# A change to a kernel

A Trainium2 kernel in Tile. Each change is traced through the code before it is run; then its result is given, and at the end why.

## The inputs

From the reference program:

~~~python
D_MODEL = 2048
BATCH = 1
SEQ = 512
DEPTH = 2
N_MIXERS = 2
N_FOX = (DEPTH + 1) // 2
N_RWKV = DEPTH // 2
FOX_HEAD_DIM = 64
FOX_HEADS = D_MODEL // FOX_HEAD_DIM
Q_BLOCK = 128
RWKV_HEAD_DIM = 64
RWKV_HEADS = D_MODEL // RWKV_HEAD_DIM
DECAY_LORA = max(32, int(round(1.8 * math.sqrt(D_MODEL) / 32)) * 32)
ICLR_LORA = max(32, int(round(1.8 * math.sqrt(D_MODEL) / 32)) * 32)
VRES_LORA = max(32, int(round(1.3 * math.sqrt(D_MODEL) / 32)) * 32)
N_SHIFT_MIX = 6
NORM_EPS = 1e-6
LNX_EPS = 64e-5
kernel_name = "fox_rwkv7_interleaved_adaln_trunk"
_drawn_inputs = setup_inputs
def setup_inputs(seed: int = 0) -> dict:
    key = jax.random.key(seed)
    ks = iter(jax.random.split(key, 40))
    D, H = D_MODEL, FOX_HEADS
    def nrm(shape, scale):
        return jax.random.normal(next(ks), shape, jnp.float32) * scale
    def uni(shape, lo, hi):
        return jax.random.uniform(next(ks), shape, jnp.float32, minval=lo, maxval=hi)
    return {
        "x": nrm((BATCH, SEQ, D), 1.0),
        "c": nrm((BATCH, D), 1.0),
        "norm_w": 1.0 + nrm((DEPTH, D), 0.02),
        "w_mod": nrm((DEPTH, D, 3 * D), D ** -0.5),
        "b_mod": nrm((DEPTH, 3 * D), 0.02),
        "fox_w_in": nrm((N_FOX, D, 4 * D + H), D ** -0.5),
        "fox_b_f": uni((N_FOX, H), 1.0, 4.0),
        "fox_q_norm_w": 1.0 + nrm((N_FOX, FOX_HEAD_DIM), 0.02),
        "fox_k_norm_w": 1.0 + nrm((N_FOX, FOX_HEAD_DIM), 0.02),
        "fox_w_out": nrm((N_FOX, D, D), D ** -0.5),
        "rwkv_mu": uni((N_RWKV, N_SHIFT_MIX, D), 0.0, 1.0),
        "rwkv_w_in": nrm((N_RWKV, 4, D, D), D ** -0.5),
        "rwkv_w0": uni((N_RWKV, D), -6.0, -1.0),
        "rwkv_w1": nrm((N_RWKV, D, DECAY_LORA), D ** -0.5),
        "rwkv_w2": nrm((N_RWKV, DECAY_LORA, D), 0.5 * DECAY_LORA ** -0.5),
        "rwkv_a0": nrm((N_RWKV, D), 0.1),
        "rwkv_a1": nrm((N_RWKV, D, ICLR_LORA), D ** -0.5),
        "rwkv_a2": nrm((N_RWKV, ICLR_LORA, D), 0.5 * ICLR_LORA ** -0.5),
        "rwkv_v0": nrm((N_RWKV, D), 0.1),
        "rwkv_v1": nrm((N_RWKV, D, VRES_LORA), D ** -0.5),
        "rwkv_v2": nrm((N_RWKV, VRES_LORA, D), 0.5 * VRES_LORA ** -0.5),
        "rwkv_k_k": 0.85 + nrm((N_RWKV, D), 0.02),
        "rwkv_k_a": 1.0 + nrm((N_RWKV, D), 0.02),
        "rwkv_r_k": nrm((N_RWKV, RWKV_HEADS, RWKV_HEAD_DIM), 0.1),
        "rwkv_lnx_w": 1.0 + nrm((N_RWKV, D), 0.02),
        "rwkv_lnx_b": nrm((N_RWKV, D), 0.02),
        "rwkv_w_out": nrm((N_RWKV, D, D), D ** -0.5),
    }
def setup_inputs(seed=0):
    import zlib
    import numpy as np
    out = dict(_drawn_inputs(seed))
    spreads = {}
    factors = {'norm_w': 3.114,
     'fox_q_norm_w': 8.0,
     'fox_k_norm_w': 8.0,
     'rwkv_a0': 3.169,
     'rwkv_v0': 2.924,
     'rwkv_lnx_w': 40.631,
     'rwkv_lnx_b': 39.123,
     'rwkv_k_k': 4.902,
     'rwkv_k_a': 2.676}
    for name, (base, spread) in spreads.items():
        noise = np.random.default_rng([zlib.crc32(name.encode()), seed]).standard_normal(out[name].shape)
        drawn = base * np.exp(spread * noise) if base else spread * noise
        out[name] = __import__('jax').numpy.asarray(drawn.astype(out[name].dtype))
    for name, factor in factors.items():
        out[name] = (out[name] * factor).astype(out[name].dtype)
    return out
~~~

## The kernel

This version passes the check below. Parts that the changes do not touch are left out, as marked.

~~~python
from contextlib import ExitStack, contextmanager
from heapq import heappop, heappush
import numpy as np
import concourse.bass as bass
import concourse.tile as tile
from concourse import mybir
from concourse.masks import make_identity
F = mybir.dt.float32
R = mybir.dt.float32r
AF = mybir.ActivationFunctionType
OP = mybir.AluOpType
AX = mybir.AxisListType
PSUM = bass.MemoryType.PSUM
DRAM = bass.MemoryType.DRAM
P = 128
T = 512
D = 2048
KT = D // P
WK = 4
H = 32
DH = 64
C = 64
NCH = T // C
LW, LA_, LV = 96, 96, 64
NS0 = 32 + 5 * P
NS1 = 6 * P
NL = LW + LA_ + LV
EDEC = float(np.exp(-0.5))
LN2 = float(np.log(2.0))
V_NW, V_BM, V_MU = 0, 2, 8
V_W0, V_A0, V_V0, V_KK, V_KA, V_RK, V_LW, V_LB = 14, 15, 16, 17, 18, 19, 20, 21
NV = 22
def wtiles(w):
    n = w.shape[1] // P
    return np.ascontiguousarray(w.reshape(KT, P, n, P).transpose(2, 1, 0, 3))
def lay(x, c, norm_w, w_mod, b_mod, fox_w_in, fox_b_f, fox_q_norm_w, fox_k_norm_w,
# ... lines 37 to 61 left out
    o["qkw"] = ac(np.stack([np.tile(fox_q_norm_w[0], 2), np.tile(fox_k_norm_w[0], 2)], 1))
# ... lines 63 to 65 left out
    def __init__(self, tc, engine):
        self.tc, self.engine, self.on, self.last, self.clock = tc, engine, False, None, None
    def __getattr__(self, name):
        f = getattr(self.engine, name)
        def issue(*a, **k):
            with ExitStack() as s:
                if self.on and self.last is not None:
                    s.enter_context(self.tc.issue_after(self.last.ins))
                self.last = f(*a, **k)
            if self.clock and name in ("matmul", "transpose"):
                o, n = a[0], 1
                for d in o.shape[1:]:
                    n *= d
                self.clock.t += (1 if a[2].dtype == R else 4) * n * o.shape[0] / P / 2400
            return self.last
        return issue
    @contextmanager
    def behind(self):
        on, self.on = self.on, True
        yield
        self.on = on
class Flow:
    def __init__(self):
        self.t, self.n, self.heap = 0, 0, []
    def start(self, at, task):
        self.n += 1
        heappush(self.heap, (at, self.n, task))
    def run(self):
        while self.heap and self.heap[0][0] <= self.t:
            at, _, task = heappop(self.heap)
            d = next(task, None)
            if d is not None:
                self.start(max(at, self.t - 0.8) + d, task)
    def drain(self):
        while self.heap:
            self.t = max(self.t, self.heap[0][0])
            self.run()
def body(ctx, tc, a, out, dbg=None, stop=0):
    nc = tc.nc
    pe, act, dve, pool, sp = (InOrder(tc, e) for e in (nc.tensor, nc.scalar, nc.vector,
                                                       nc.gpsimd, nc.sync))
    dbg = dbg or {}
    cp = ctx.enter_context(tc.tile_pool(name="cp", bufs=1))
    wp = ctx.enter_context(tc.tile_pool(name="wp", bufs=4))
# ... lines 110 to 112 left out
    def act_pool(name, bufs):
        ast.close()
        cur["a"] = ast.enter_context(tc.tile_pool(name=name, bufs=bufs, side="right",
                                                   reuse_waits="tile"))
    pst = ExitStack()
    ctx.callback(pst.close)
    def psum(name, **tags):
        pst.close()
        cur["p"] = pst.enter_context(tc.tile_pool(name=name, bufs=1, space=PSUM,
                                                  reuse_waits="tile"))
        cur["t"] = tags
        assert sum(tags.values()) <= 8
    dr = ctx.enter_context(tc.tile_pool(name="dr", bufs=1, space=DRAM))
    def bank(tag, bufs=None):
        return cur["p"].tile([P, T], F, tag=tag, bufs=cur["t"][tag], name=tag)
    vecs = cp.tile([P, NV, KT], F, name="vecs")
    sp.dma_start(vecs, a["vecs"])
    qkw = cp.tile([P, 2], F, name="qkw")
    sp.dma_start(qkw, a["qkw"])
    bf = cp.tile([32, 1], F, name="bf")
    sp.dma_start(bf, a["bf"])
    ident = cp.tile([P, P], F, name="ident")
    make_identity(nc, ident)
    blk = cp.tile([P, P], F, name="blk")
# ... lines 137 to 139 left out
    onesD = cp.tile([P, P], F, name="onesD")
    pool.memset(onesD, 1.0 / D)
    eps = cp.tile([P, 1], F, name="eps")
    pool.memset(eps, 1e-6)
    one = cp.tile([P, 1], F, name="one")
    pool.memset(one, 1.0)
    qwn = cp.tile([P, 1], F, name="qwn")
    pool.tensor_scalar(qwn, qkw[:, 0:1], DH ** -0.5, None, op0=OP.mult)
    bsc = cp.tile([P, 2, KT], F, name="bsc")
    for l in range(2):
        pool.tensor_scalar(bsc[:, l, :], vecs[:, V_BM + 3 * l + 1, :], 1.0, None, op0=OP.add)
    mraw = cp.tile([P, 6, 2 * KT], F, name="mraw")
    shift = cp.tile([P, 2, KT], F, name="shift")
    scale = cp.tile([P, 2, KT], F, name="scale")
    gate = cp.tile([P, 2, KT], F, name="gate")
    lneps = cp.tile([P, 1], F, name="lneps")
    pool.memset(lneps, 64e-5)
    nfloor = cp.tile([P, 1], F, name="nfloor")
    pool.memset(nfloor, -2.0 ** 26 * 1e-24 / DH)
    floor = cp.tile([P, 1], F, name="floor")
    pool.memset(floor, 2.0 ** 26 * 1e-24 / DH)
    oka = cp.tile([P, KT], F, name="oka")
    pool.tensor_scalar(oka, vecs[:, V_KA, :], -1.0, 1.0, op0=OP.mult, op1=OP.add)
    lnb = cp.tile([P, 1], F, name="lnb")
    pool.memset(lnb, 10.0 * LN2)
    center = cp.tile([P, P], F, name="center")
    pool.tensor_tensor(out=center, in0=ident, in1=blk, op=OP.subtract)
    blkr = cp.tile([P, P], R, name="blkr")
    act.activation(blkr, blk, AF.Copy)
    centerr = cp.tile([P, P], R, name="centerr")
    act.activation(centerr, center, AF.Copy)
    vfT = dr.tile([KT, P, T], F, name="vfT")
    x1d = dr.tile([KT, P, T], F, name="x1d")
    qrow = dr.tile([4, H, T], F, name="qrow")
    krow = dr.tile([4, H, T], F, name="krow")
    h1d = dr.tile([KT, P, T + 1], F, name="h1d")
    atd = dr.tile([KT, P, NCH, C], F, name="atd")
    bkd = dr.tile([KT, P, 2, NCH, C], F, name="bkd")
    qtd = dr.tile([KT, P, NCH, C], F, name="qtd")
    mld = dr.tile([4, P, 32, 32], F, name="mld")
    qld = dr.tile([4, P, 32, 32], F, name="qld")
    kTd = dr.tile([KT, P, T], F, name="kTd")
    ipd = dr.tile([KT, P, T], F, name="ipd")
    aad = dr.tile([KT, P, T], F, name="aad")
    svd = dr.tile([KT, P, T], F, name="svd")
    rTd = dr.tile([KT, P, T], F, name="rTd")
    vvd = dr.tile([KT, P, T], F, name="vvd")
    vtd = dr.tile([KT, T, P], F, name="vtd")
    ypd = dr.tile([KT, P, T], F, name="ypd")
    gd = dr.tile([KT, P, T], F, name="gd")
    mxd = dr.tile([3, KT, P, T], F, name="mxd")
    ogd = dr.tile([KT, P, T], F, name="ogd")
    zrd = dr.tile([KT, P, T], F, name="zrd")
    def act_hi(hi, src):
        act.activation(hi, src, AF.Copy)
    def split(hi, lo, src):
        act_hi(hi, src)
        dve.tensor_tensor(out=lo, in0=src, in1=hi, op=OP.subtract)
    def new_act(k):
        hi = cur["a"].tile([P, T], R, tag="hi", name="hi")
        lo = cur["a"].tile([P, T], R, tag="lo", name="lo")
        return hi, lo
    def wload(src, nk, m, tag="", pool_=None, bufs=None):
        q = pool_ or wp
        raw = q.tile([P, nk, m], F, tag="raw" + tag, name="raw", bufs=bufs or (3 if q is wp else None))
        sp.dma_start(raw, src)
        hi = q.tile([P, nk, m], R, tag="whi" + tag, name="whi", bufs=bufs)
        lo = q.tile([P, nk, m], R, tag="wlo" + tag, name="wlo", bufs=bufs)
        split(hi, lo, raw)
        return hi, lo
    def mm3(o, w, k, x, first, last, m0=0, m1=P):
        wh, wl = w
        xh, xl = x
        pe.matmul(o, wh[:, k, m0:m1], xh, start=first, stop=False)
        pe.matmul(o, wl[:, k, m0:m1], xh, start=False, stop=False)
        pe.matmul(o, wh[:, k, m0:m1], xl, start=False, stop=last)
    def proj(src, A):
        o = bank("pj")
        for h in range(0, KT, WK):
            w = wload(src[:, h:h + WK, :], WK, P)
            for k in range(WK):
                mm3(o, w, k, A[h + k], h + k == 0, h + k == KT - 1)
        return o
    mdone = set()
    def mod_unit(mp, cb, l, part, t):
        for h in range(2):
            s = slice(h * D // 2, (h + 1) * D // 2)
            w = mp.tile([P, D // 2], F, tag="wm", name="wm", bufs=3)
# ... lines 228 to 241 left out
    def silu_c(mp):
        cb = mp.tile([P, D], F, name="cb", bufs=1)
        sp.dma_start(cb, a["c"].broadcast_to([P, D]))
        i = act.activation(cb, cb, AF.Silu)
        return cb, i
    def table(name, after):
        with tc.issue_after(after.ins):
            i = act.preload_act_table_set(name)
        return tc.issue_after(i.ins)
    def rstd_of(q, src, e, ev, tag, refine=True, bufs=None):
        r = q.tile([P, T], F, tag=tag, name=tag, bufs=bufs)
        act.activation(r, src, AF.Ln, bias=e)
        act.activation(r, r, AF.Exp, scale=-0.5)
        if refine:
            u = q.tile([P, T], F, tag=tag + "u", name=tag + "u", bufs=1)
            dve.scalar_tensor_tensor(out=u, in0=src, scalar=ev, in1=r, op0=OP.add, op1=OP.mult)
            dve.scalar_tensor_tensor(out=u, in0=u, scalar=-0.5, in1=r, op0=OP.mult, op1=OP.mult)
            dve.scalar_tensor_tensor(out=r, in0=u, scalar=1.5, in1=r, op0=OP.add, op1=OP.mult)
        return r
    def load(q, src, tag, shape=(P, T), bufs=None):
        t = q.tile(list(shape), F, tag=tag, name=tag, bufs=bufs)
        sp.dma_start(t, src)
        return t
    freed, pos = set(), [0]
    def backbone(fl, tiles, at, ready, ends, lead=6):
        units = [(i, k) for i, t in enumerate(tiles) for k in range(t[4] if len(t) > 4 else 0, KT)]
        parts = [tiles[i][0][:, k:k + WK, :] for i, k in units[::WK]]
        ws = {}
        def fetch(i):
            raw = wp.tile([P, WK, P], F, tag="raw", name="raw", bufs=3)
            sp.dma_start(raw, parts[i])
            yield 3.5
            while ws and max(ws) < i - 1:
                yield 0.2
            hi = wp.tile([P, WK, P], R, tag="whi", name="whi")
            lo = wp.tile([P, WK, P], R, tag="wlo", name="wlo")
            act_hi(hi, raw)
            yield 1
            dve.tensor_tensor(out=lo, in0=raw, in1=hi, op=OP.subtract)
            ws[i] = hi, lo
        def ending(task, i):
            yield from task
            freed.add(i)
        for i in range(3):
            for _ in fetch(i):
                pass
        for i in range(3, len(parts)):
            at.setdefault(WK * (i - 3), []).append(fetch(i))
        for u, (i, k) in enumerate(units):
            src, acts, done, j = tiles[i][:4]
            first = u == 0 or units[u - 1][0] != i
            while first and i > 1 and i - 2 not in freed:
                fl.t += 0.2
                fl.run()
            if first:
                o = bank("pj")
                at.setdefault(u + max(0, KT - k - lead), []).append(ending(done(j, o, i), i))
            pos[0] = u
            for t in at.pop(u, ()):
                fl.start(fl.t, t)
            fl.run()
            while (id(acts), k) not in ready or u // WK not in ws:
                fl.t += 0.2
                fl.run()
            mm3(o, ws[u // WK], k % WK, acts[k], first, k == KT - 1)
            if k == KT - 1:
                ends.add(i)
    NZ = 9
    A = []
    act_pool("ap0", 16)
    psum("ps0", pj=2, ss=1, S=2, tr=2, pv=1)
    with ExitStack() as s0:
        lq = s0.enter_context(tc.tile_pool(name="lq", bufs=2, reuse_waits="tile"))
# ... lines 315 to 317 left out
        zq = zst.enter_context(tc.tile_pool(name="zs", bufs=1, side="right", reuse_waits="tile"))
        cbp = cst.enter_context(tc.tile_pool(name="cb", bufs=1, side="right", reuse_waits="tile"))
        zs = [zq.tile([P, T], F, name=f"zs{i}") for i in range(NZ)]
        with tc.tile_pool(name="st0", bufs=2, reuse_waits="tile") as q:
            xs = []
            for k in range(KT):
                x = q.tile([P, T], F, tag=f"r{k}", name=f"x{k}", bufs=1)
                sp.dma_start(x, a["xT"][k])
                xs.append(x)
            acc = q.tile([P, T], F, name="acc", bufs=1)
            act.activation(acc, xs[0], AF.Square)
            for k in range(1, KT):
                sq = q.tile([P, T], F, tag="sq", name="sq")
# ... lines 331 to 339 left out
            for k in range(KT):
# ... lines 341 to 344 left out
                xn = q.tile([P, T], F, tag="xn", name="xn")
# ... lines 346 to 355 left out
                for j in range(NZ):
# ... lines 357 to 362 left out
                    else:
                        z = q.tile([P, T], F, tag="zt", name="zt")
                        act.activation(z, o, AF.Copy)
                        pool.tensor_tensor(out=zs[j], in0=zs[j], in1=z, op=OP.add)
        fl = Flow()
        freed.clear()
        ends, cut, lock, sdone, odone, gdone, ready = (set() for _ in range(7))
# ... lines 370 to 372 left out
        q = sq0.enter_context(tc.tile_pool(name="at", bufs=2, reuse_waits="tile"))
        cmask = q.tile([P, T], F, name="cmask", bufs=1)
# ... lines 375 to 377 left out
        def until(i):
            while i is not None and i not in ends:
                yield 0.2
        def norm(j, i, o, e):
# ... lines 382 to 385 left out
            sq = q.tile([P, T], F, tag="sq", name="sq", bufs=1)
            act.activation(sq, o, AF.Square)
            yield 0.6
            h = q.tile([P, T], R, tag="sqh", name="h", bufs=1)
            l = q.tile([P, T], R, tag="sql", name="l", bufs=1)
# ... lines 391 to 398 left out
            r = q.tile([P, T], F, tag="rs", name="rs", bufs=1)
# ... lines 400 to 402 left out
            u = q.tile([P, T], F, tag="rsu", name="rsu", bufs=1)
# ... lines 404 to 407 left out
            t = q.tile([P, T], F, tag="t", name="t")
# ... lines 409 to 414 left out
        HS = (slice(0, 64), slice(64, 128))
        OFF = [0, 1, 3, 6]
        def gates(fp):
            u, e, lf = (q.tile([P, T], F, tag="Sm", name=n, bufs=3)[0:32] for n in "uel")
# ... lines 419 to 426 left out
            on, cum = (q.tile([P, T], F, tag=f"pT{i}0", name="on", bufs=1)[0:32]
# ... lines 428 to 432 left out
            for i, (sg, row, r0) in enumerate(((1.0, qrow, 2), (-1.0, krow, 0))):
                hr = q.tile([P, T], R, tag=f"k1{i}", name="cr", bufs=1)[0:32]
                pr = q.tile([P, 10 * P], F, tag="pr", name="cs")
# ... lines 436 to 445 left out
        def score(qk, pr, i):
# ... lines 447 to 449 left out
            S = bank("S")
# ... lines 451 to 453 left out
            Sm = q.tile([P, T], F, tag="Sm", name="Sm", bufs=3)
            mx = q.tile([P, 3], F, tag="mx", name="mx", bufs=6)
# ... lines 456 to 463 left out
            rc = q.tile([P, 1], F, tag="rc", name="rc", bufs=4)
            dve.reciprocal(rc, mx[:, 2:3])
            pool.tensor_scalar(pi, pi, rc, 1.0, op0=OP.mult, op1=OP.mult)
        def pair(j):
# ... lines 468 to 470 left out
            qs, ks = (q.tile([68, 2, T], R, tag=n + "2", name=n + "2", bufs=1) for n in "qk")
# ... lines 472 to 474 left out
            for h in range(2):
                s, t = HS[h], HS[1 - h]
                q1, k1 = (q.tile([P, T], R, tag=f"{n}1{h}", name=n + "1", bufs=1)
# ... lines 478 to 493 left out
            for h in range(2):
                prs.append(q.tile([P, 10 * P], F, tag="pr", name="pr"))
# ... lines 496 to 503 left out
            for h in range(2):
                ts = []
                for b in range(4):
# ... lines 507 to 512 left out
                    t = q.tile([P, m], F, tag=f"pT{h}{b}", name="pT", bufs=1)
# ... lines 514 to 528 left out
            t = lq.tile([P, T], F, tag="og", name="og")
# ... lines 530 to 533 left out
        def values(j, o, e):
            yield from until(e)
            vT = q.tile([P, T], F, tag="vT", name="vT", bufs=1)
# ... lines 537 to 543 left out
            v = q.tile([P, 4, P], F, tag="vt", name="vt")
# ... lines 545 to 547 left out
        def first():
            t = lq.tile([P, T], F, tag="z", name="k0")
            act.activation(t, st[2], AF.Copy)
            fl.start(fl.t, norm(0, 0, st[1], None))
            fl.start(fl.t + 0.4, gates(st[0]))
            yield 4
            fl.start(fl.t, norm(0, 1, t, None))
            fl.start(fl.t, values(0, st[3], None))
            yield 4
            fl.start(fl.t, norm(1, 0, st[4], None))
            yield 3
            fl.start(fl.t, norm(1, 1, st[5], None))
        def zfin(j, o, e):
            yield from until(e)
            z = q.tile([P, T], F, tag="zt", name="zt", bufs=2)
            act.activation(z, o, AF.Copy)
            yield 0.6
            pool.tensor_tensor(out=zs[j], in0=zs[j], in1=z, op=OP.add)
            yield 1.5
            sp.dma_start(zrd[j], zs[j])
        def mods(us):
            for u in us:
                fl.start(fl.t, mod_unit(q, cb, *u))
                yield MOD
        def zed(j, o, e):
            z = lq.tile([P, T], F, tag="z", name="z")
# ... lines 574 to 605 left out
        def gatings():
# ... lines 607 to 612 left out
            xp.append(s0.enter_context(tc.tile_pool(name="x1", bufs=1)))
            gz.append(gst.enter_context(tc.tile_pool(name="gz", bufs=1, reuse_waits="tile")))
            for j in range(KT - 2):
                while j not in zdone:
                    yield 0.2
                fl.start(fl.t, gate0(j))
                yield G0
        def halve(k, g):
            G.append(new_act(k))
            act_hi(G[k][0], g)
            yield 0.6
            dve.tensor_tensor(out=G[k][1], in0=g, in1=G[k][0], op=OP.subtract)
            ready.add((id(G), k))
        def gated_act(k):
            while k not in gdone:
                yield 0.2
            yield from halve(k, gs[k])
        def output(j, o, e):
            xr = load(lq, a["xT"][j], "z")
            yield from until(e)
            x = xp[0].tile([P, T], F, name=f"x1{j}")
            dve.scalar_tensor_tensor(out=x, in0=o, scalar=gate[:, 0, j:j + 1], in1=xr,
                                     op0=OP.mult, op1=OP.add)
            sp.dma_start(x1d[j], x)
            x1.append(x)
            if j == 0:
                act.preload_act_table_set("natural_log_exp_and_others")
                acc.append(xp[0].tile([P, T], F, name="acc"))
                act.activation(acc[0], x, AF.Square)
            else:
                sq = lq.tile([P, T], F, tag="og", name="sq")
                act.activation(sq, x, AF.Square)
                if j == KT - 1:
                    acc.append(sq)
                    return
                pool.tensor_tensor(out=acc[0], in0=acc[0], in1=sq, op=OP.add)
        SCORE, MOD, G0 = 2.0, 8.5, 2
        G, x1, acc, xp, gz = [], [], [], [], []
        free = {"g0": 4}
        gs = {}
# ... lines 653 to 659 left out
        fl.start(0, mods([(0, 2, t) for t in range(KT)] + [(1, 1, t) for t in range(KT)] +
                         [(1, 0, t) for t in range(KT)] + [(1, 2, t) for t in range(KT)]))
        fl.start(0, gatings())
        tiles = [(a["wz"][j], A, zfin, j, KT - WK) for j in range(NZ)]
        tiles.append((a["wv"][1], A, values, 1))
        for j in range(2, KT):
            for i, w in enumerate(("wq", "wk")):
                tiles.append((a[w][j], A, lambda j, o, e, i=i: norm(j, i, o, e), j))
            tiles.append((a["wv"][j], A, values, j))
        tiles += [(a["wz"][j], A, zed, j) for j in range(NZ, KT)]
        at = {}
        nu = KT * len(tiles) - NZ * (KT - WK)
        for k in range(KT - 2):
            at.setdefault(nu - 16 + k, []).append(gated_act(k))
        ready |= {(id(A), k) for k in range(KT)}
        tiles += [(a["wo0"][j], G, output, j) for j in range(KT)]
        backbone(fl, tiles, at, ready, ends)
        fl.drain()
        gst.close()
        for e in (pe, dve, act):
            e.on = False
        ss = bank("ss")
        for i, t in enumerate(acc):
            pe.matmul(ss, onesD, t, start=i == 0, stop=i == 1)
        r1 = xp[0]
# ... lines 685 to 689 left out
        A = []
        ks = [bank(t) for t in ("pj", "pj", "x", "x", "S", "S")]
        with tc.tile_pool(name="st1", bufs=2, reuse_waits="tile") as q:
            for k in range(KT):
                xn = q.tile([P, T], F, tag="xn", name="xn")
                dve.scalar_tensor_tensor(out=xn, in0=x1[k], scalar=scale[:, 1, k:k + 1],
                                         in1=rstd1, op0=OP.mult, op1=OP.mult)
                hp = q.tile([P, T + 1], F, tag="hp", name="hp")
# ... lines 698 to 702 left out
                d = q.tile([P, T], F, tag="d", name="d")
                dve.tensor_tensor(out=d, in0=hp[:, 0:T], in1=hp[:, 1:], op=OP.subtract)
                m = q.tile([P, T], F, tag="m", name="m")
# ... lines 706 to 708 left out
                for i, n in ((1, 0), (2, 5)):
                    m = q.tile([P, T], F, tag=f"m{n}", name="m")
                    act.activation(m, d, AF.Copy, scale=vecs[:, V_MU + n, k:k + 1])
                    pool.tensor_tensor(out=m, in0=m, in1=hp[:, 1:], op=OP.add)
                    sp.dma_start(mxd[i, k], m)
                for i, o in enumerate(ks):
                    mm3(o, w, 0, A[k], k == 0, k == KT - 1, i * P, (i + 1) * P)
    def col(v, j):
        return vecs[:, v, j:j + 1]
    def c3(t):
        return t.rearrange("p (c t) -> p c t", c=NCH)
    fl = Flow()
    NK = KT - len(ks)
    UR = NK * KT
    UV = UR + KT * KT
    UZ = UV + KT * KT
    UO = UZ + KT * KT
    mq = ctx.enter_context(tc.tile_pool(name="mq", bufs=2, reuse_waits="tile"))
    pools = ExitStack()
    ctx.callback(pools.close)
    q = pools.enter_context(tc.tile_pool(name="kq", bufs=2, reuse_waits="tile"))
    rms = []
    tables = ExitStack()
    ctx.callback(tables.close)
    tab = set()
    ends, ups, vd, qd, rd, yd, zd = (set() for _ in range(7))
    def until(i):
        while i not in ends:
            yield 0.2
    NHP = 5
    free = {"m": NHP, "eN": 1, "bk": 1, "B": 1, "gab": 12, "qt": 5, "half": 4, "prk": 2, "sv": 1}
    rings = {"S": {}, "x": {}}
    def need(tag):
        r = rings[tag]
        while len(r) > 1 and r[len(r) - 2] > fl.t:
            yield 0.2
        r[len(r)] = 1e9
        return len(r) - 1
    def read(tag, n):
        rings[tag][n] = fl.t + 0.7
    def means(q, w, x, th, tl):
        hi = q.tile([P, T], R, tag=th, name="mhi")
        lo = q.tile([P, T], R, tag=tl, name="mlo")
        act_hi(hi, x)
        yield 0.6
        dve.tensor_tensor(out=lo, in0=x, in1=hi, op=OP.subtract)
        yield 1.8
        n = yield from need("S")
        ss = bank("S")
        pe.matmul(ss, w, hi, start=True, stop=False)
        pe.matmul(ss, w, lo, start=False, stop=True)
        return ss, n
    def take(tag):
        while not free[tag]:
            yield 0.2
        free[tag] -= 1
    def mixed(i, to, k):
        yield from take("m")
        while (i, k) not in premixed:
            yield 0.2
        m = load(mq, mxd[i, k], "hp", bufs=NHP)
        yield 2
        while len(to) < k or pos[0] < (UV, UR, UZ)[i] - 16 + k:
            yield 0.2
        to.append(new_act(k))
        act_hi(to[k][0], m)
        yield 0.5
        dve.tensor_tensor(out=to[k][1], in0=m, in1=to[k][0], op=OP.subtract)
        ready.add((id(to), k))
        free["m"] += 1
    premixed = {(i, k) for i in (1, 2) for k in range(KT)}
    def keep(j, o):
        t = mq.tile([P, T], F, tag="z", name="kt")
        act.activation(t, o, AF.Copy)
        yield 1.5
        sp.dma_start(kTd[j], t)
    lspan = ((0, LW), (LW, LW + LA_), (LW + LA_, NL))
    lb, la = [], []
    def lora_k(q, k):
        if k == 0:
            lb.extend(bank(t) for t in "SSy")
        hp = load(mq, h1d[k], "hp", (P, T + 1), bufs=NHP)
        raw = load(q, a["lora"][k], "rawl", (P, NL))
        yield 4
        wh = q.tile([P, 1, NL], R, tag="whl", name="whl")
        wl = q.tile([P, 1, NL], R, tag="wll", name="wll")
        act_hi(wh[:, 0], raw)
        ns = (1, 4, 3)
        ms = [q.tile([P, T], F, tag=f"m{n}", name="m", bufs=1 + (n == 3)) for n in ns]
        d = q.tile([P, T], F, tag="d", name="d")
        pool.tensor_tensor(out=d, in0=hp[:, 0:T], in1=hp[:, 1:], op=OP.subtract)
        ts = [tuple(q.tile([P, T], R, tag=f"m{x}{n}", name="m" + x) for x in "hl") for n in ns]
# ... lines 801 to 823 left out
    def lora_act(q):
        for o, (m0, m1), fn, nm in zip(lb, lspan, (AF.Tanh, AF.Copy, AF.Copy), "wav"):
            t = q.tile([m1 - m0, T], F, tag="t", name="t", bufs=1)
            act.activation(t, o[0:m1 - m0], fn)
            h = q.tile([m1 - m0, T], R, tag=nm + "h", name=nm + "h", bufs=1)
            l = q.tile([m1 - m0, T], R, tag=nm + "l", name=nm + "l", bufs=1)
            split(h, l, t)
            la.append((h, l))
    uw = {}
    def lora_w(q, g, n):
        nm, rows = (("w2", LW), ("a2", LA_), ("v2", LV))[n]
        raw = load(q, a[nm][:, g * T:(g + 1) * T], "w2r", (rows, T), bufs=3)
        wh = q.tile([rows, T], R, tag="w2h", name="w2h", bufs=6)
        wl = q.tile([rows, T], R, tag="w2l", name="w2l", bufs=6)
        yield 5
        act_hi(wh, raw)
        yield 1.2
        dve.tensor_tensor(out=wl, in0=raw, in1=wh, op=OP.subtract)
        yield 1.2
        uw[g, n] = wh, wl
    def lora_up(q, j, n):
        while (j // 4, n) not in uw:
            yield 0.2
        v = (V_W0, V_A0, V_V0)[n]
# ... lines 848 to 853 left out
        t = q.tile([P, T], F, tag="sig", name="sig", bufs=3)
        yield 0.7
        i = act.activation(t, o, AF.Sigmoid, bias=col(v, j))
        if n == 0:
            yield 0.8
            ip = q.tile([P, T], F, tag="ip", name="ip")
# ... lines 860 to 867 left out
    def values(j, o, e):
# ... lines 869 to 872 left out
        sv = load(vq, svd[j], "sv", bufs=1)
# ... lines 874 to 887 left out
        vt = vq.tile([P, 4, P], F, tag="vt", name="vt", bufs=1)
# ... lines 889 to 895 left out
    def keys(q, j):
# ... lines 897 to 900 left out
        sq = q.tile([P, T], F, tag="sq", name="sq")
        act.activation(sq, kt, AF.Square, scale=col(V_KK, j))
        eI = eIs[0]
# ... lines 904 to 908 left out
        t = q.tile([P, T], F, tag="t", name="t")
# ... lines 910 to 913 left out
        eN = q.tile([P, NCH, C], F, tag="eN", name="eN")
        act.activation(eN, c3(ip), AF.Exp, scale=EDEC)
        yield 2
        kk = q.tile([P, NCH, C], F, tag="kk", name="kk")
        dve.scalar_tensor_tensor(out=kk, in0=c3(kt), scalar=col(V_KK, j), in1=c3(t),
                                 op0=OP.mult, op1=OP.mult)
        at = q.tile([P, NCH, C], F, tag="at", name="at", bufs=2)
# ... lines 921 to 925 left out
        bk = q.tile([P, 2, NCH, C], F, tag="bk", name="bk")
# ... lines 927 to 934 left out
        dve.tensor_tensor(out=bk[:, 1], in0=kk, in1=eN, op=OP.mult)
        free["eN"] += 1
        yield 1
        sp.dma_start(atd[j], at)
        sp.dma_start(bkd[j], bk)
        yield from take("gab")
        gab = q.tile([P, 2, 4, C], F, tag="gab", name="gab", bufs=12)
        for h in range(2):
            s = slice(64 * h, 64 * h + 64)
            n = yield from need("S")
            g = bank("S")
            for c in range(4):
                pe.matmul(g[:, c * P:(c + 1) * P],
                          bk[s, 0, 2 * c:2 * c + 2].rearrange("p c t -> p (c t)"),
                          at[s, 2 * c:2 * c + 2].rearrange("p c t -> p (c t)"),
                          start=True, stop=True)
            yield 0.7
# ... lines 952 to 971 left out
    def invert(q, grp):
        yield 3
        m = q.tile([P, 32, 32], F, tag="lane", name="lane", bufs=2)
        sp.dma_start(m, mld[grp])
        for s in range(1, 31):
            n = 31 - s
            t = q.tile([P, s, n], F, tag="lt", name="lt")
# ... lines 979 to 990 left out
    def inverse(q, j):
# ... lines 992 to 995 left out
        RS = (slice(0, 32), slice(32, 64)), (slice(64, 96), slice(96, 128))
# ... lines 997 to 1002 left out
        t11 = q.tile([P, NCH, 32], F, tag="t11", name="t11", bufs=2)
# ... lines 1004 to 1007 left out
        us = q.tile([P, NCH, 32], F, tag="us", name="us", bufs=2)
# ... lines 1009 to 1038 left out
    HS = (slice(0, 64), slice(64, 128))
    OS = (slice(64, 128), slice(0, 64))
    QP, GP, staged = [], [], {}
    HC = NCH // 2
    def stage(q, j):
        eI = q.tile([P, NCH, C + 1], F, tag="eI", name="eI", bufs=2)
        rt = load(q, rTd[j], "rt", bufs=2)
        bk = q.tile([P, NCH, 2, C], F, tag="bk", name="bk", bufs=2)
# ... lines 1047 to 1051 left out
        dec = q.tile([P, NCH], F, tag="dec", name="dec", bufs=3)
        yield from take("prk")
        prk = q.tile([P, NCH, C], F, tag="prk", name="prk", bufs=2)
        sp.dma_start(prk, ipd[j].rearrange("p (c t) -> p c t", c=NCH))
        rv = c3(rt)
        for cc in range(2):
            yield from take("half")
            cs = slice(HC * cc, HC * cc + HC)
            L, SV = ([q.tile([P, HC] + w, F, tag=f"{n}{h}", name=f"{n}{h}", bufs=4)
# ... lines 1061 to 1079 left out
    def stage_half(q, j, cc, L, SV, qp, gp, bk, eI, rv, dec, prk):
# ... lines 1081 to 1122 left out
        for h in range(2):
# ... lines 1124 to 1130 left out
            t = q.tile([P, HC, C], F, tag=f"tok{h}", name="tok", bufs=4)
# ... lines 1132 to 1142 left out
        bv = q.tile([P, T], F, tag="bv", name="bv", bufs=2)
# ... lines 1144 to 1149 left out
    def hop():
        n = fl.t // HOP
        while fl.t // HOP == n:
            yield 0.1
    def chain(q, j):
        active.add(j)
        y = bank("y")
        for c in range(NCH):
# ... lines 1158 to 1170 left out
            xs = q.tile([P, C], F, tag="xs", name="xs", bufs=4)
# ... lines 1172 to 1202 left out
        ys = q.tile([P, T], F, tag="ys", name="ys")
# ... lines 1204 to 1206 left out
        while j not in staged:
# ... lines 1208 to 1211 left out
        dc = q.tile([P, T], F, tag="ys", name="dc")
        sq = q.tile([P, T], F, tag="sq", name="sq", bufs=2)
# ... lines 1214 to 1234 left out
    def recept(j, o, e):
        yield from until(e)
        t = mq.tile([P, T], F, tag="z", name="r")
        act.activation(t, o, AF.Copy)
        yield 1.5
        sp.dma_start(rTd[j], t)
        rd.add(j)
    def gated(j, o, e):
        yield from until(e)
        z = mq.tile([P, T], F, tag="z", name="z")
# ... lines 1245 to 1247 left out
        while j not in yd:
# ... lines 1249 to 1257 left out
        else:
            while len(G) < j:
                yield 0.2
            yield from halve(j, z)
    def halve(k, g):
        G.append(new_act(k))
        act_hi(G[k][0], g)
        yield 0.6
        dve.tensor_tensor(out=G[k][1], in0=g, in1=G[k][0], op=OP.subtract)
        ready.add((id(G), k))
    def gated_act(k):
        while k not in zd:
            yield 0.2
        g = load(mq, gd[k], "hp", bufs=NHP)
        yield 3
        yield from halve(k, g)
    def output(j, o, e):
        x = load(mq, x1d[j], "m", bufs=2)
        yield from until(e)
        dve.scalar_tensor_tensor(out=x, in0=o, scalar=gate[:, 1, j:j + 1], in1=x,
                                 op0=OP.mult, op1=OP.add)
        sp.dma_start(out[j], x)
    def kept(j, o, e):
        yield from until(e)
        yield from keep(j, o)
    STW = 5
    DG, DINV = (3,), 25
    HOP = 2.15
    INV, KEY = 50, 9.8
    def side(q):
# ... lines 1288 to 1296 left out
        q = pools.enter_context(tc.tile_pool(name="uq", bufs=2, reuse_waits="tile"))
        for n in range(3):
            fl.start(fl.t, lora_w(q, 0, n))
        rmask = q.tile([P, NCH, C], F, name="rmask", bufs=1)
# ... lines 1301 to 1304 left out
        yield 2
        for j in range(KT):
            for n in range(3):
                if j % 4 == 0 and j < KT - 4:
                    fl.start(fl.t, lora_w(q, j // 4 + 1, n))
                fl.start(fl.t, lora_up(q, j, n))
                yield 0.8
        while len(ups) < 3 * KT:
            yield 0.2
        yield 3
        pools.close()
        kp = pools.enter_context(tc.tile_pool(name="kp", bufs=1, reuse_waits="tile"))
        eIs.append(kp.tile([P, NCH, C + 1], F, name="eI"))
        for i in range(5):
            qts.append(kp.tile([P, NCH, C], F, name=f"qt{i}"))
# ... lines 1320 to 1331 left out
        rk = pools.enter_context(tc.tile_pool(name="rk", bufs=1, reuse_waits="tile"))
        vqs.append(rk)
        for i in range(4):
            QP.append([rk.tile([P, HC, C], F, name=f"QP{i}{h}") for h in range(2)])
            GP.append([rk.tile([P, HC, C], F, name=f"GP{i}{h}") for h in range(2)])
# ... lines 1337 to 1339 left out
        def stages():
            for j in range(KT):
                while j not in rd:
                    yield 0.2
                yield from stage(rk, j)
        fl.start(fl.t, stages())
        due = 0
        for j in range(KT):
# ... lines 1348 to 1352 left out
            if "v" in dbg:
                print("chain", j, fl.t, len(ends))
            fl.start(fl.t, chain(rk, j))
            yield 0.1
    vqs = []
    fl.start(0, side(q))
    Av, Ar, Az, G = [], [], [], []
    ready = {(id(A), k) for k in range(KT)}
    at = {}
    for k in range(KT):
        for i, (u, to) in enumerate(((UV, Av), (UR, Ar), (UZ, Az))):
            at.setdefault(u - 22 + k, []).append(mixed(i, to, k))
        if k < KT - 2:
            at.setdefault(UO - 17 + k, []).append(gated_act(k))
    tiles = [(a["wk1"][j], A, kept, j) for j in range(KT - NK, KT)]
    tiles += [(a["wr"][j], Ar, recept, j) for j in range(KT)]
    tiles += [(a["wv1"][j], Av, values, j) for j in range(KT)]
    tiles += [(a["wz1"][j], Az, gated, j) for j in range(KT)]
    tiles += [(a["wo1"][j], G, output, j) for j in range(KT)]
    for e in (pe, dve, act):
        e.on = True
    pe.clock = fl
    freed.clear()
    backbone(fl, tiles, at, ready, ends)
    fl.drain()
def build(nc, arrays, dbg=(), stop=0):
    a = {k: nc.dram_tensor("in_" + k, v.shape, mybir.dt.from_np(v.dtype),
                           kind="ExternalInput").ap() for k, v in arrays.items()}
    out = nc.dram_tensor("out_0_dram", (KT, P, T), F, kind="ExternalOutput").ap()
    d = {k: nc.dram_tensor("dbg_" + k, s, F, kind="ExternalOutput").ap() for k, s in dbg}
    with tile.TileContext(nc) as tc, ExitStack() as ctx:
        body(ctx, tc, a, out, d, stop)
    return out
def kernel(**inputs):
    import concourse.bacc as bacc
    from concourse.bass_utils import run_bass_kernel_spmd
    arrays = lay(**{k: np.asarray(v) for k, v in inputs.items()})
    nc = bacc.Bacc("TRN2", target_bir_lowering=False, num_devices=1)
    build(nc, arrays)
    r = run_bass_kernel_spmd(nc, [{"in_" + k: v for k, v in arrays.items()}], core_ids=[0])
    o = r.results[0]["out_0_dram"]
    return np.ascontiguousarray(o.reshape(D, T).T)[None]
~~~

## The check

Each version is built for the chip and then run in the instruction-level simulator with its race detector on. The run must end, and the outputs must be finite and agree with the reference within bounds. A version can fail by a data race, a semaphore race, a deadlock, NaN or inf, wrong values, a read of memory that it has not written, or a refusal by the build. The simulator fills memory that was never written with NaN and refuses most reads of bytes that still belong to an earlier tile. Tile gives a tile its slot at its first write; tiles of one tag take their slots in the order in which the code first writes them, while other ready work may be reordered; a deadlock over slots is found when the kernel is built.

## Change 1, to the kernel above

~~~diff
--- before.py
+++ after.py
@@ -262,48 +262,68 @@
         t = q.tile(list(shape), F, tag=tag, name=tag, bufs=bufs)
         sp.dma_start(t, src)
         return t
-    freed, pos = set(), [0]
-    def backbone(fl, tiles, at, ready, ends, lead=6):
-        units = [(i, k) for i, t in enumerate(tiles) for k in range(t[4] if len(t) > 4 else 0, KT)]
-        parts = [tiles[i][0][:, k:k + WK, :] for i, k in units[::WK]]
-        ws = {}
-        def fetch(i):
+    freed, spent = set(), set()
+    PLEAD = 4
+    def backbone(fl, tiles, at, ready, ends, pairs=(), lead=6):
+        units, i = [], 0
+        while i < len(tiles):
+            us = [[(n, k) for k in range(t[4] if len(t) > 4 else 0, KT)]
+                  for n, t in enumerate(tiles[i:i + 1 + (i in pairs)], i)]
+            units += us[0][:PLEAD] if len(us) > 1 else us[0]
+            for u, v in zip(us[0][PLEAD:], us[1] if len(us) > 1 else ()):
+                units += [u, v]
+            if len(us) > 1:
+                units += us[1][KT - PLEAD:]
+            i += len(us)
+        starts = {}
+        for i, k in units:
+            starts.setdefault((i, k // WK), (i, k))
+        parts = list(starts)
+        ws, used = {}, set()
+        def fetch(n):
+            i, h = parts[n]
             raw = wp.tile([P, WK, P], F, tag="raw", name="raw", bufs=3)
-            sp.dma_start(raw, parts[i])
+            sp.dma_start(raw, tiles[i][0][:, h * WK:h * WK + WK, :])
             yield 3.5
-            while ws and max(ws) < i - 1:
+            while n and parts[n - 1] not in ws or n > 3 and parts[n - 4] not in used:
                 yield 0.2
             hi = wp.tile([P, WK, P], R, tag="whi", name="whi")
             lo = wp.tile([P, WK, P], R, tag="wlo", name="wlo")
             act_hi(hi, raw)
             yield 1
             dve.tensor_tensor(out=lo, in0=raw, in1=hi, op=OP.subtract)
-            ws[i] = hi, lo
+            ws[parts[n]] = hi, lo
         def ending(task, i):
             yield from task
             freed.add(i)
-        for i in range(3):
-            for _ in fetch(i):
+        for n in range(3):
+            for _ in fetch(n):
                 pass
-        for i in range(3, len(parts)):
-            at.setdefault(WK * (i - 3), []).append(fetch(i))
-        for u, (i, k) in enumerate(units):
+        for n in range(3, len(parts)):
+            at.setdefault(starts[parts[n - 3]], []).append(fetch(n))
+        last = {id(t[1]): i for i, t in enumerate(tiles)}
+        banks, seen = {}, set()
+        for i, k in units:
             src, acts, done, j = tiles[i][:4]
-            first = u == 0 or units[u - 1][0] != i
+            first = i not in seen
             while first and i > 1 and i - 2 not in freed:
                 fl.t += 0.2
                 fl.run()
             if first:
-                o = bank("pj")
-                at.setdefault(u + max(0, KT - k - lead), []).append(ending(done(j, o, i), i))
-            pos[0] = u
-            for t in at.pop(u, ()):
+                seen.add(i)
+                banks[i] = bank("pj")
+                at.setdefault((i, max(k, KT - lead)), []).append(ending(done(j, banks[i], i), i))
+            for t in at.pop((i, k), ()):
                 fl.start(fl.t, t)
             fl.run()
-            while (id(acts), k) not in ready or u // WK not in ws:
+            while (id(acts), k) not in ready or (i, k // WK) not in ws:
                 fl.t += 0.2
                 fl.run()
-            mm3(o, ws[u // WK], k % WK, acts[k], first, k == KT - 1)
+            mm3(banks[i], ws[i, k // WK], k % WK, acts[k], first, k == KT - 1)
+            if k % WK == WK - 1:
+                used.add((i, k // WK))
+            if last[id(acts)] == i:
+                spent.add((id(acts), k))
             if k == KT - 1:
                 ends.add(i)
     NZ = 9
@@ -623,10 +643,12 @@
             yield 0.6
             dve.tensor_tensor(out=G[k][1], in0=g, in1=G[k][0], op=OP.subtract)
             ready.add((id(G), k))
-        def gated_act(k):
-            while k not in gdone:
-                yield 0.2
-            yield from halve(k, gs[k])
+        def gathering():
+            for k in range(KT - 2):
+                while k not in gdone or (id(A), k) not in spent:
+                    yield 0.1
+                fl.start(fl.t, halve(k, gs[k]))
+                yield 0.3
         def output(j, o, e):
             xr = load(lq, a["xT"][j], "z")
             yield from until(e)
@@ -668,12 +690,11 @@
             tiles.append((a["wv"][j], A, values, j))
         tiles += [(a["wz"][j], A, zed, j) for j in range(NZ, KT)]
         at = {}
-        nu = KT * len(tiles) - NZ * (KT - WK)
-        for k in range(KT - 2):
-            at.setdefault(nu - 16 + k, []).append(gated_act(k))
+        n = len(tiles)
+        at[n - 2, 0] = [gathering()]
         ready |= {(id(A), k) for k in range(KT)}
         tiles += [(a["wo0"][j], G, output, j) for j in range(KT)]
-        backbone(fl, tiles, at, ready, ends)
+        backbone(fl, tiles, at, ready, ends, {n - 2, n} if 1 else ())
         fl.drain()
         gst.close()
         for e in (pe, dve, act):
@@ -719,10 +740,6 @@
         return t.rearrange("p (c t) -> p c t", c=NCH)
     fl = Flow()
     NK = KT - len(ks)
-    UR = NK * KT
-    UV = UR + KT * KT
-    UZ = UV + KT * KT
-    UO = UZ + KT * KT
     mq = ctx.enter_context(tc.tile_pool(name="mq", bufs=2, reuse_waits="tile"))
     pools = ExitStack()
     ctx.callback(pools.close)
@@ -762,20 +779,23 @@
         while not free[tag]:
             yield 0.2
         free[tag] -= 1
-    def mixed(i, to, k):
-        yield from take("m")
-        while (i, k) not in premixed:
-            yield 0.2
-        m = load(mq, mxd[i, k], "hp", bufs=NHP)
-        yield 2
-        while len(to) < k or pos[0] < (UV, UR, UZ)[i] - 16 + k:
-            yield 0.2
+    def mixed(i, to, old, k, m):
+        while len(to) < k or k and (id(old), k - 1) not in spent:
+            yield 0.1
         to.append(new_act(k))
         act_hi(to[k][0], m)
         yield 0.5
-        dve.tensor_tensor(out=to[k][1], in0=m, in1=to[k][0], op=OP.subtract)
+        e = pool if (k + 1) % (2, 2, 99)[i] == 0 else dve
+        e.tensor_tensor(out=to[k][1], in0=m, in1=to[k][0], op=OP.subtract)
         ready.add((id(to), k))
         free["m"] += 1
+    def mixing(i, to, old):
+        for k in range(KT):
+            while (i, k) not in premixed:
+                yield 0.2
+            yield from take("m")
+            fl.start(fl.t + 2, mixed(i, to, old, k, load(mq, mxd[i, k], "hp", bufs=NHP)))
+            yield 0.1
     premixed = {(i, k) for i in (1, 2) for k in range(KT)}
     def keep(j, o):
         t = mq.tile([P, T], F, tag="z", name="kt")
@@ -835,7 +855,7 @@
         raw = load(q, a[nm][:, g * T:(g + 1) * T], "w2r", (rows, T), bufs=3)
         wh = q.tile([rows, T], R, tag="w2h", name="w2h", bufs=6)
         wl = q.tile([rows, T], R, tag="w2l", name="w2l", bufs=6)
-        yield 5
+        yield 6.5
         act_hi(wh, raw)
         yield 1.2
         dve.tensor_tensor(out=wl, in0=raw, in1=wh, op=OP.subtract)
@@ -937,6 +957,7 @@
         yield 1
         sp.dma_start(atd[j], at)
         sp.dma_start(bkd[j], bk)
+        yield 1.5
         yield from take("gab")
         gab = q.tile([P, 2, 4, C], F, tag="gab", name="gab", bufs=12)
         for h in range(2):
@@ -1265,12 +1286,18 @@
         yield 0.6
         dve.tensor_tensor(out=G[k][1], in0=g, in1=G[k][0], op=OP.subtract)
         ready.add((id(G), k))
-    def gated_act(k):
-        while k not in zd:
-            yield 0.2
-        g = load(mq, gd[k], "hp", bufs=NHP)
-        yield 3
+    def gated_act(k, g):
+        while len(G) < k or k and (id(Az), k - 1) not in spent:
+            yield 0.1
         yield from halve(k, g)
+        free["m"] += 1
+    def gathering():
+        for k in range(KT - 2):
+            while k not in zd:
+                yield 0.2
+            yield from take("m")
+            fl.start(fl.t + 2.5, gated_act(k, load(mq, gd[k], "hp", bufs=NHP)))
+            yield 0.1
     def output(j, o, e):
         x = load(mq, x1d[j], "m", bufs=2)
         yield from until(e)
@@ -1302,7 +1329,7 @@
         pool.memset(rmask[:, :, 0:1], 0.0)
         rms.append(rmask)
         lora_act(q)
-        yield 2
+        yield 3.5
         for j in range(KT):
             for n in range(3):
                 if j % 4 == 0 and j < KT - 4:
@@ -1359,11 +1386,6 @@
     Av, Ar, Az, G = [], [], [], []
     ready = {(id(A), k) for k in range(KT)}
     at = {}
-    for k in range(KT):
-        for i, (u, to) in enumerate(((UV, Av), (UR, Ar), (UZ, Az))):
-            at.setdefault(u - 22 + k, []).append(mixed(i, to, k))
-        if k < KT - 2:
-            at.setdefault(UO - 17 + k, []).append(gated_act(k))
     tiles = [(a["wk1"][j], A, kept, j) for j in range(KT - NK, KT)]
     tiles += [(a["wr"][j], Ar, recept, j) for j in range(KT)]
     tiles += [(a["wv1"][j], Av, values, j) for j in range(KT)]
@@ -1373,7 +1395,11 @@
         e.on = True
     pe.clock = fl
     freed.clear()
-    backbone(fl, tiles, at, ready, ends)
+    n0, n1, n2, n3 = NK, NK + KT, NK + 2 * KT, NK + 3 * KT
+    for n, task in ((n0, mixing(1, Ar, A)), (n1, mixing(0, Av, Ar)), (n2, mixing(2, Az, Av)),
+                    (n3, gathering())):
+        at[n - 2, 0] = [task]
+    backbone(fl, tiles, at, ready, ends, {n - i for n in (n0, n1, n2, n3) for i in (0, 2)})
     fl.drain()
 def build(nc, arrays, dbg=(), stop=0):
     a = {k: nc.dram_tensor("in_" + k, v.shape, mybir.dt.from_np(v.dtype),
~~~

### Trace

1. Hunks in order.
- `backbone` walks a list of (tile, k) units in which paired tiles are interleaved. Weight parts are keyed (tile, k//WK), `used` guards the four `whi`/`wlo` slots, `spent` records the last read of an activation, `banks[i]` holds the `pj` banks, and `pos` is gone.
- First phase: `gathering` replaces the timed `gated_act`; pairs are {n-2, n}.
- UR, UV, UZ and UO are removed.
- `mixed`/`mixing` use the `hp` tiles, `free["m"]` and `hi`/`lo` slots; some low halves move to `pool`.
- Delays: 5 to 6.5 in `lora_w`, 1.5 more before `take("gab")`, 2 to 3.5 after `lora_act`.
- Second phase: `gathering`, and pairs from n0..n3 = 10, 26, 42, 58.

2. Unit order. For pair (8, 9), `us[0][:PLEAD]` gives (8,0)..(8,3). The zip gives (8,4),(9,0) up to (8,15),(9,11). `us[1][KT - PLEAD:]` gives (9,12)..(9,15). That is 4 + 24 + 4 = 32 units, each k once and ascending per tile. `first` and `k == KT - 1` therefore still mark start and stop correctly. The pair set {8,10,24,26,40,42,56,58} never overlaps itself, because `i += len(us)` steps over the partner.

3. PSUM. Two accumulation groups are now open at once. Do they share a bank? `banks[i] = bank("pj")` gives each its own tile with `pj=2` in the first phase, and the Trainium skill says that the first matmul of a group clears written-bits only in its own 2 KiB bank. Tile 9 asks for tile 7 in `freed` before it takes a bank; tile 10 asks for tile 8, whose last matmul is (8,15), five units before (9,15). The groups stay apart.

4. Weight ring. Parts of the pair in first-use order: p0=(8,0), p1=(8,1), p2=(9,0), p3=(8,2), p4=(9,1), p5=(8,3), p6=(9,2), p7=(9,3). They finish in the same order: (8,3), (8,7), (9,3), (8,11), (9,7), (8,15), (9,11), (9,15). `parts[n - 4] not in used` makes p5 wait for p1, finished before (8,12), and p6 for p2, finished before (9,8). Every part can arrive before its need. For n = 0, 1, 2 the condition reduces to `n and parts[n - 1] not in ws`, already false, so the opening `for _ in fetch(n): pass` ends. The z tiles start at k=12 with only part (i,3), which `starts` handles.

5. `at` keys. The caller sets `at[n - 2, 0]` before `backbone`, which then uses `setdefault`, so fetches append. The ending key `(i, max(k, KT - lead))` is (i,10) normally and (i,12) for z tiles, where it is popped in the same unit. No key is placed behind the walk.

6. Identity keys. `spent` is not cleared between phases. Could `id(A)` of phase 0 recur? The old `tiles` list keeps the old A and G alive until the new `tiles` is assigned, by which time the new A, Av, Ar, Az and G exist. The ids differ.

7. First-phase `gathering`. `last[id(A)]` is n-1, so `(id(A), k)` enters `spent` after (n-1,k) is emitted. G[k] then takes the slot of A[k] with all its reads already emitted. Halves started at the same `fl.t` pop in order of `self.n`, so `G[k]` indexes correctly. Tile n needs `ready` for G, which needs only units before tile n. G[14] and G[15] come from `zed`, left out.

8. Does `mixed` claim a slot too early? The condition is `k and (id(old), k - 1) not in spent`: Ar[k] is written when A[k-1], not A[k], is spent, and Ar[0] needs nothing. With 17 slots, `act_hi(to[k], m)` takes the slot of A[k-1] and must wait for matmul (9,k-1), and ACT is in order. That matmul is already issued by then, so weights of (9,k) issued on ACT behind it close no cycle here. Units take 3 × 0.213 = 0.64 by `clock`; put (8,0) at 0.
- k=0: p2 is fetched from (7,12), at -2.56, so its `act_hi` falls near 1. The first `mixed` starts at `fl.t + 2`. The weights precede it.
- k=4: p4 is fetched from (8,4) at 2.56, its `act_hi` near 6.1 to 6.7. Ar[4] waits for (9,3), unit 11, and is written around 7.7.
- k=8: p6 is fetched from (8,8) at 7.68, `act_hi` near 11.3. Ar[8] follows (9,7) at 12.2, so around 12.8.
- k=12: p7 near 12.5; Ar[12] after 17.3.
The weights lead each time.

9. Another path to weigh: ACT could be held for a time between some write and the emission of a matmul that it waits for. A side task that issues an ACT result and a PE user of it inside that window would close a cycle, since PE is in order too. `means` has 0.6 + 1.8 between its ACT write and its matmul; `lora_w` has 1.2 + 1.2 before `uw`; after `lora_act` there is now 3.5. These are all above 2. The `rings` wait is only `fl.t + 0.7`, so reuse of an `S` or `x` bank after an ACT read could fall inside such a window. The deciding lines of `lora_up`, `chain` and `keys` are left out, so this remains a possibility and not a finding.

10. `free["m"]`. `mixing` takes one of 5 before each load and `mixed` returns it after the low half is issued. The oldest outstanding k waits only on `spent`, which the backbone advances, so five held tiles cannot block themselves. Second-phase `gathering` takes in the same order and `gated_act` returns the unit. Tile 58 needs 56 in `freed`; `gated` for 56 may need `len(G) >= 14`, hence (57,12), emitted before (58,0). No hang follows.

11. Pool operands. `e.tensor_tensor(out=to[k][1], in0=m, in1=to[k][0])` runs on `pool` for odd k of i=0 and 1. All three are SBUF tiles, so the no-PSUM rule holds, and partitions match one to one. The output is float32r; the Trainium skill does not say that GpSimd may not write it. `(k + 1) % 99` is never 0 for k<16, so i=2 stays on DVE. Tile's tracking orders the matmul behind the pool write, since `ready` is added only after that write is issued.

12. Removed names. `pos`, UR, UV, UZ, UO and both timed `gated_act` uses have no printed reader left. `n = len(tiles)` is a plain local of `body`; the printed closures bind their own n. Close endings in a pair, 5 units or 3.2 apart, only bring `z` reuse nearer, and each such write waits on a DMA rather than on PE.

13. Weighing. Nothing printed is wrong on every schedule: values, slot order and banks hold. The riskiest new access is `act_hi(to[k], m)` into the slot of A[k-1]; the line that bounds it is `(id(old), k - 1) not in spent`. The residual danger is an in-order ACT/PE cycle found by the build, with float32r on `pool` a smaller one. The forecast is a pass.

Verdict before the run: it passes the check (chance of passing: 69 in 100).

### Result

The version passed the check.

## Why change 1 passed

A near version deadlocked:

~~~text
DeadlockException: Deadlock detected!
Tile m_24658 (needed by I-24659, InstDMACopy from kernel.py::74) is waiting for a slot of tag 'm' (without tag= or offset=, a tile's tag is its name) of pool 'mq' (bufs=2); all of that tag's slots are held by m_24532, m_24573.
Tile eI_21096 (needed by I-21259, InstMemset from kernel.py::74) is waiting for a slot of tag 'eI' (without tag= or offset=, a tile's tag is its name) of pool 'rk' (bufs=2); all of that tag's slots are held by eI_20190, eI_20708.
[cut]
~~~

From that version to this one:

~~~diff
--- before.py
+++ after.py
@@ -280,5 +280,5 @@
             starts.setdefault((i, k // WK), (i, k))
         parts = list(starts)
-        ws = {}
+        ws, used = {}, set()
         def fetch(n):
             i, h = parts[n]
@@ -286,5 +286,5 @@
             sp.dma_start(raw, tiles[i][0][:, h * WK:h * WK + WK, :])
             yield 3.5
-            while n and parts[n - 1] not in ws:
+            while n and parts[n - 1] not in ws or n > 3 and parts[n - 4] not in used:
                 yield 0.2
             hi = wp.tile([P, WK, P], R, tag="whi", name="whi")
@@ -321,4 +321,6 @@
                 fl.run()
             mm3(banks[i], ws[i, k // WK], k % WK, acts[k], first, k == KT - 1)
+            if k % WK == WK - 1:
+                used.add((i, k // WK))
             if last[id(acts)] == i:
                 spent.add((id(acts), k))
~~~

The tightest place is the four-slot weight ring. In the earlier kernel `at.setdefault(WK * (i - 3), ...)` started the fetch of part i at the first unit of part i-3. Tiles then ran one after another, so part i-4 already had all its matmuls issued.

Interleaving ends that. In pair (58, 59), part (58,3) replaces (58,1) in the ring, and its fetch starts at (59,0), with (58,5), (58,6) and (58,7) still to issue. Five units of 0.64 reach (58,7) after 3.2. The fetch writes only after its `yield 3.5` and once (59,1) is in `ws`; the fetch of (59,1) starts one unit earlier and takes 3.5 and 1, so that is at about 3.86. A stall that adds `fl.t += 0.2` four times without a matmul uses up that 0.66. `act_hi(hi, raw)` would then be issued ahead of a matmul that still reads the old slot.

The `n > 3 and parts[n - 4] not in used` test, with `used.add((i, k // WK))`, holds the fetch until that matmul is issued.

The near version differs only in lacking this and deadlocked in the build. Its message names tag 'm', which `output` loads, and 'eI' of `rk`. Likely these are work stuck behind an ACT write that waits for a later matmul, while PE needs ACT results behind it. The message is cut, and the part shown does not name `whi`. The rule comes from the code and from the diff between the two versions.

On a chip. No chip run of this version is shown, and a pass in the simulator leaves that open.

The trace in hindsight. The forecast was right. Step 4 decided it: it quotes the new test and recounts the finishing order correctly, though it does not say what happens without that test. Step 13 then names `act_hi(to[k], m)` as the riskiest access, while the near version failed without the weight-ring guard.

Step 12 is false in "each such write waits on a DMA rather than on PE": in the first phase's pair {n, n+1}, `output` loads `xr` under tag "z", and that slot is released by `dve.scalar_tensor_tensor`, which reads `o` from PE.

The pass settles for the build step 9's doubt about `S` and `x` reuse, and step 11's about float32r on `pool` in the checker. Step 9 rested on left-out lines of `lora_up`, `chain` and `keys`; step 10 partly on those of `gated`.

To carry over. When a loop that feeds a fixed ring of slots is interleaved, recount whether the tile a new fetch displaces has had its last read issued before the new write, including when the modelled clock stalls. A fetch distance that was enough for sequential tiles may no longer be.
